# A change to a kernel

A Trainium2 kernel in raw Bass. Each change is traced through the code before it is run; then its result is given, and at the end why.

## The inputs

From the reference program:

~~~python
D_MODEL = 1024
BATCH = 1
SEQ = 512
DEPTH = 1
MEM_LEN = 256
D_MIX = D_MODEL
HEAD_DIM = 64
SG_WIDTH = D_MIX // 2
SG_GROUPS = SG_WIDTH // HEAD_DIM
SG_CHUNK = 128
NSA_WIDTH = D_MIX - SG_WIDTH
NSA_HEADS = NSA_WIDTH // HEAD_DIM
NSA_KV_HEADS = 2
NSA_GROUP = NSA_HEADS // NSA_KV_HEADS
KV_WIDTH = NSA_KV_HEADS * HEAD_DIM
N_BRANCH = 3
CMP_BLOCK = 32
CMP_STRIDE = 16
CMP_HIDDEN = 256
SLC_BLOCK = 64
SLC_TOPK = 16
WINDOW = 512
Q_BLOCK = 128
FORCE_SCORE = 1e4
IN_COLS = 2 * SG_WIDTH + NSA_WIDTH + 6 * KV_WIDTH + NSA_HEADS * N_BRANCH
MEM_HEADS = 4
MEM_HEAD_DIM = 128
D_FF = 4 * D_MODEL
EPS = 1e-6
DEPTH_2 = 2
CTX_LEN = 256
GRID_W = 64
BLOCK = 128
WINDOW_2 = 128
ROPE_BASE = 10000.0
NEG_INF = -1e30
H_A = 8
HKV_A = 2
G_A = H_A // HKV_A
HD_A = 64
SCALE_A = HD_A ** -0.5
H_B = 8
Q_LORA = 384
KV_LORA = 256
NOPE_B = 64
ROPE_B = 32
V_B = 64
SCALE_B = (NOPE_B + ROPE_B) ** -0.5
W_C = 512
CONV_K = 3
W_BRANCH = 512
D_IN = sum(IN_SIZES)
_drawn_inputs = setup_inputs
def setup_inputs(seed=0):
    out = dict(first_inputs(seed))
    for name, value in second_inputs(seed + 1).items():
        if name != "x":
            out[name + "_2"] = value
    return out
def setup_inputs(seed=0):
    import zlib
    import numpy as np
    out = dict(_drawn_inputs(seed))
    spreads = {}
    factors = {'sg_ln_g': 3.626,
     'sg_ln_b': 8.0,
     'q_norm_g': 4.827,
     'k_norm_g': 4.498,
     'cmp_b1': 4.65,
     'cmp_b2': 2.822,
     'norm_mem_g': 8.0,
     'mem_kv_norm_g': 8.0,
     'mem_q_norm_g': 8.0,
     'mem_k_norm_g': 8.0,
     'ctx_2': 3.513,
     'b_mod_2': 5.667,
     'g_post_2': 4.857,
     'sink_2': 8.0,
     'g_qa_2': 8.0,
     'w_qb_2': 3.324,
     'g_kva_2': 8.0}
    for name, (base, spread) in spreads.items():
        noise = np.random.default_rng([zlib.crc32(name.encode()), seed]).standard_normal(out[name].shape)
        drawn = base * np.exp(spread * noise) if base else spread * noise
        out[name] = jnp.asarray(drawn.astype(out[name].dtype))
    for name, factor in factors.items():
        out[name] = (out[name] * factor).astype(out[name].dtype)
    return out
~~~

## The kernel

This version passes the check below. Parts that the changes do not touch are left out, as marked.

~~~python
from contextlib import ExitStack
from dataclasses import dataclass
from typing import Any, Callable
import numpy as np
import concourse.bass as bass
from concourse import mybir
F32 = mybir.dt.float32
F32R = mybir.dt.float32r
BF16 = mybir.dt.bfloat16
ACT = mybir.ActivationFunctionType
ALU = mybir.AluOpType
AX = mybir.AxisListType
# ... lines 13 to 15 left out
NC = 256
NT = NX + NC
# ... lines 18 to 42 left out
    def done(self, name, *key):
        assert (name, *key) not in self.table, (name, key)
        home = HOME.get(name, name)
        self.count[home] = self.count.get(home, 0) + 1
        self.table[(name, *key)] = self.count[home]
        return self.sem(home), 1
# ... lines 49 to 52 left out
    def at(self, name, *key):
        return self.sem(HOME.get(name, name)), self.known[(name, *key)] if self.known else 1
class Ring:
    def __init__(self, n, known):
        self.order, self.free, self.where, self.known = list(range(n)), [()] * (n + 1), {}, known
# ... lines 58 to 62 left out
        before, self.free[i] = self.free[i], freed
# ... lines 64 to 70 left out
class Block:
# ... lines 72 to 81 left out
    def of(self, W):
# ... lines 83 to 86 left out
    rows, at = {}, [0, 0, 0]
# ... lines 88 to 99 left out
def const_arrays():
    p = np.arange(128)
    parts = []
# ... lines 103 to 115 left out
    rb = np.zeros((128, 96))
# ... lines 117 to 146 left out
def weight_blocks(I, C):
# ... lines 148 to 152 left out
    def cut(name, src, part=None, kt=8):
# ... lines 154 to 170 left out
    W = I["w_in"][0]
# ... lines 172 to 203 left out
    at = 12
# ... lines 205 to 217 left out
    for l in range(2):
        W = I["w_in_2"][l]
# ... lines 220 to 222 left out
        for half in range(2):
# ... lines 224 to 256 left out
def drain(steps):
    for _ in steps:
        pass
# ... lines 260 to 266 left out
def build(nc, I, C, out, known):
    ctx = ExitStack()
    with ctx:
        marks = Marks(nc, ctx, known and known["marks"])
        done, landed, at = marks.done, marks.landed, marks.at
        rings = {name: Ring(n, known and known[name]) for name, n in
                 (("ps", 4), ("sa", 4), ("sd", 3), ("rb", 2), ("rs", 4), ("sx", 2))}
        ps, sa, sd, rb, rs, sx = rings.values()
        blocks = weight_blocks(I, C)
        split = [b for b in blocks if b.split]
        of = {}
# ... lines 278 to 285 left out
        def sb(name, *shape, dt=F32, scope=ctx):
            return scope.enter_context(nc.sbuf_tensor(name, list(shape), dt))
        HH, HL = sb("HH", 128, 8, NT, dt=F32R), sb("HL", 128, 8, NT, dt=F32R)
# ... lines 289 to 292 left out
        SA = [sb(f"SA{i}", 128, NT) for i in range(4)]
        SD = [sb(f"SD{i}", 128, NT) for i in range(3)]
        with ExitStack() as sk:
            KVLl = sb("KVLl", 128, 2, NT, dt=F32R, scope=sk)
        RB = [sb(f"RB{i}", 128, NT) for i in range(2)]
        RS, GX = sb("RS", 128, 5, 8), sb("GX", 128, 8)
# ... lines 299 to 362 left out
        with ExitStack() as s2:
            AC, QS = [sb(f"AC{i}", 128, NT, scope=s2) for i in range(2)], sb("QS", 128, 8, scope=s2)
# ... lines 365 to 368 left out
        rows, _ = vec_layout()
# ... lines 370 to 378 left out
        def P(*key):
            return PS[ps[key]]
# ... lines 381 to 391 left out
        TURNS = {0: {"x": (0, NX, 0), "c": (NX, NC, 1)}, 1: {"x": (0, 256, 0), "c": (256, 256, 0)}}
        LATE = (4, 5, 6, 7, 0, 1, 2, 3)
        def beside(late, early):
            early = iter(early)
            for _ in late:
                next(early, None)
            drain(early)
        nts = (NT, NX)
        def unit(qk, span, parts, m, put, ready=(), gate=None, first=True, last=True, rowmask=False,
                 masks=(), sink=None, lies=None, factor=None, late=()):
# ... lines 402 to 432 left out
        def b_units(l, half):
            units = []
            for p in range(2):
                for n in range(nts[l] // 128):
                    for e in range(2):
# ... lines 438 to 442 left out
                        units.append(unit(qk, (128 * c0, 768),
                                          [(c * 128, 128, VB[:, c, i * 64:(i + 1) * 64]) for c in range(c0, 6)], 64, (h // 2, n),
                                          [("qr", l, half, i), ("kbr", l, half, i)],
                                          late=[("vb", l, half, 0), ("vb", l, half, 1)] if (p, n) == (0, 0) else [],
                                          factor=QN[:, n:n + 1]))
            return fresh(units)
        def a_units(l):
            units = []
            for p in range(4):
                for n in range(nts[l] // 128):
                    kvh = p // 2
                    for h in (2 * p, 2 * p + 1):
# ... lines 455 to 460 left out
                        parts = [(128 + 128 * c, 128, V(4 + c)) for c in range(2)]
                        wl = 0
                        if n < 4:
                            b0, b1 = max(0, n - 1), min(4, n + 2)
                            wl = (b1 - b0) * 128
# ... lines 466 to 476 left out
        class Attention:
# ... lines 478 to 495 left out
            def S(self, u):
# ... lines 497 to 516 left out
        class Pairs:
# ... lines 518 to 524 left out
            def S(self, u):
# ... lines 526 to 547 left out
        def tensor_program(pe):
            def slot(key, *freed):
                i, before = ps.take(key if isinstance(key, tuple) else (key,), *freed)
                for m in before:
                    pe.wait_ge(*at(*m))
                return PS[i]
            def whole(b):
                pe.wait_ge(*at("wl", b.s))
                return WH[b.s % NH], WL[b.s % NH]
# ... lines 557 to 559 left out
            def linear(name, x, width, freed, ready=None, parts=None, pace=0, after=None, cut=0, to=None):
                for b in of[name] if parts is None else [of[name][p] for p in parts]:
                    for c in range(0, b.cols, 128):
                        j, m = 2 * b.part + c // 128, min(128, b.cols - c)
                        n = width(j) if callable(width) else width
                        if pace:
                            yield
                        D = slot((to or name, j), *freed(j))
                        if c == 0:
                            wh, wl = whole(b)
                        for k in range(b.kt):
                            if pace and k and k % pace == 0:
                                yield
                            if ready is not None and j == 0:
                                for r in ready(k):
                                    pe.wait_ge(*at(*r))
                            xh, xl = x(k)
                            h, lo = wh[:, k, c:c + m], wl[:, k, c:c + m]
                            d = n if cut and k >= cut else 0
                            first, last = k in (0, cut), k in (b.kt - 1, cut - 1)
                            for o, w in cols_of(n):
                                pe.matmul(D[0:m, d + o:d + o + w], h, xh[:, o:o + w], start=first, stop=False)
                                pe.matmul(D[0:m, d + o:d + o + w], h, xl[:, o:o + w], start=False, stop=False)
                            for o, w in cols_of(n):
                                t = pe.matmul(D[0:m, d + o:d + o + w], lo, xh[:, o:o + w], start=False, stop=last)
                        t.then_inc(*done("lin", to or name, j))
                        if after is not None:
                            after(j)
            def linear_sides(name, tiles, n, freed, ready):
                b = of[name][0]
                Ds, (wh, wl) = {}, whole(b)
                for s, (o, w) in enumerate(cols_of(n)):
                    for j in range(tiles):
# ... lines 593 to 595 left out
                        for k in range(b.kt):
# ... lines 597 to 600 left out
                            xh, xl = HH[:, k, o:o + w], HL[:, k, o:o + w]
# ... lines 602 to 606 left out
            def linear_pair(name, x, n, freed, ready):
                b = of[name][0]
                Ds = [slot((name, j), *freed(j)) for j in range(2)]
                wh, wl = whole(b)
                for k in range(b.kt):
                    for r in ready(k):
                        pe.wait_ge(*at(*r))
                    xh, xl = x(k)
                    for j, D in enumerate(Ds):
                        h, lo = (w[:, k, 128 * j:128 * j + 128] for w in (wh, wl))
                        for o, w in cols_of(n):
                            pe.matmul(D[:, o:o + w], h, xh[:, o:o + w], start=k == 0, stop=False)
                            pe.matmul(D[:, o:o + w], h, xl[:, o:o + w], start=False, stop=False)
                        for o, w in cols_of(n):
                            t = pe.matmul(D[:, o:o + w], lo, xh[:, o:o + w], start=False, stop=k == b.kt - 1)
                        if k == b.kt - 1:
                            t.then_inc(*done("lin", name, j))
            def linear_tok(b, x, ready, ntok, *freed, pace=0):
                D = slot((b.name, b.part), *freed)
                wh, wl = whole(b)
                for i in range(ntok):
                    for k in range(8):
# ... lines 629 to 632 left out
                        xh, xl = (a[:, i * 128:(i + 1) * 128] for a in x(k))
                        to = D[:, i * 256:(i + 1) * 256]
# ... lines 635 to 650 left out
            def add_columns(D, c0, n, src, first, last):
                for c in range(n // 128):
                    t = pe.matmul(D[:, c0 + c:c0 + c + 1], src[:, c * 128:(c + 1) * 128], cm("ones")[:, 0:1],
                                  start=first and c == 0, stop=last,
                                  skip_group_check=True)
                return t
# ... lines 657 to 689 left out
            def soft(A, u):
                un, S = A.units[u], A.S(u)
# ... lines 692 to 702 left out
            def turn(A, u):
                parts, src = A.units[u]["parts"], A.pb(u)
# ... lines 705 to 808 left out
            def mod_step(i):
# ... lines 810 to 814 left out
                W = loaded(b)
# ... lines 816 to 867 left out
            def hidden(kv):
                D = slot(("cmph", kv), ("hpre", kv))
                pe.wait_ge(*at("fb", kv))
                for u in range(2):
                    W = loaded(of[f"cw{kv}"][u])
# ... lines 873 to 876 left out
            def second(kv):
# ... lines 878 to 887 left out
                W = loaded(of[f"cx{kv}"][0])
# ... lines 889 to 951 left out
            drain(linear("wo", hx(NX), NX, lambda j: [("xa", j)],
                         lambda k: [("hl_p", "am", k)] if k < 4 else [low("bt", k - 4)], cut=4,
                         after=lambda j: norm_between("bt", 4, j)))
# ... lines 955 to 959 left out
            drain(linear("mq", hx(NX), NX, lambda j: [("qmr", j)], lambda k: [low("n2", k)], after=norm_of_head))
# ... lines 961 to 970 left out
            drain(linear("mo", lambda k: (oh[:, k, :], ol[:, k, :]), NX, lambda j: [("xm", j)],
# ... lines 972 to 980 left out
            for g in range(4):
                for h in range(4):
                    drain(linear(f"f{g}", hx(NX), NX, lambda j: [("fr", g, j)], (lambda k: [low("n3", k)]) if g == 0 else None, [h],
                                 after=(lambda j: norm_between("n3", 8, j)) if g == 0 else None))
                    mod_next()
                for h in range(4):
                    drain(linear(f"e{g}", lambda k: (FH[:, k, :], FL[:, k, :]), NX, lambda j: [("xf", g, j)],
# ... lines 988 to 990 left out
            for l in range(2):
# ... lines 992 to 997 left out
                def rope(key, *freed):
                    return slot(("rope", l, *key), *freed)
                queries = lambda j: [("qll", l, j)]
                if l == 0:
                    linear_pair("ql0", hx(NT), nt, queries, ready)
                    drain(linear("ql0", hx(NT), nt, queries, parts=[1]))
                    def query_sums(j):
                        if j == 0:
# ... lines 1006 to 1012 stand in the diff
                    next(tile)
                    next(tile)
                    spread_columns("o0c", NC)
                    spread_columns("h1c", NC)
# ... lines 1017 to 1023 stand in the diff
                D = rope(("k",), ("rt", l, "k"))
                pe.wait_ge(*at("kl", l))
                pe.matmul(D[0:96, 0:512], cm("rotB")[0:96, :], KL[0:96, 0:512], start=True, stop=True).then_inc(*done("rot", l, "k"))
                for half in range(2):
                    ps.order = [0, 1, 2, 3]
                    b = of[f"wqb{l}"][half]
                    wh, wl = (b.of(w) for w in whole(b))
                    for i in range(4):
                        D = slot(("qb", l, half, i), ("qbc", l, half, i))
                        for k in range(3):
                            if half + i == 0:
                                pe.wait_ge(*at("qll", l, k))
                            h, lo = wh[:, k, i * 96:(i + 1) * 96], wl[:, k, i * 96:(i + 1) * 96]
# ... lines 1037 to 1044 left out
                    b = of[f"wkvb{l}"][half]
                    wh, wl = (b.of(w) for w in whole(b))
# ... lines 1047 to 1062 left out
                    for g in range(2):
                        D = slot(("vb", l, half, g), ("vb", l, half, g))
                        for i in range(3):
                            to, tok = D[:, i * 256:(i + 1) * 256], slice((3 * g + i) * 128, (3 * g + i + 1) * 128)
# ... lines 1067 to 1072 left out
                def merge(b):
                    drain(linear(f"z{b}{l}", hx(NT), nt, lambda j: [("zm", b, l, j)]))
                    for u in range(4):
                        drain(linear(f"g{b}{l}", hx(NT), nt, lambda j: [("gate", b, l, j)], parts=[u]))
                        drain(linear(f"b{b}{l}", lambda k: (YH[:, k, 0:nt], YL[:, k, 0:nt]), nt, lambda j: [("mm", b, l, j)],
                                     lambda k: [("yl", b, l, k)], [u]))
                merge(1)
                def turn_tile(j):
# ... lines 1081 to 1083 left out
                    pe.matmul(D[:, 0:512], cm("rotA"), SA[sa[src]][:, 0:512], start=True, stop=True).then_inc(*done("rot", l, *key))
# ... lines 1085 to 1090 left out
                ps.order = [0, 1, 2, 3]
                for i, _ in enumerate(linear(f"kq{l}", hx(NT), lambda j: nt if 0 < j < 5 else NT,
# ... lines 1093 to 1097 left out
                drain(linear(f"cc{l}", hx(NT), nt, lambda j: [("cc_", l, j)]))
                drain(linear(f"uc{l}", hx(NT), nt, lambda j: [("uc_", l, j)]))
                drain(linear(f"bc{l}", hx(NT), nt, lambda j: [("bc_", l, j)]))
                merge(2)
                def half(side):
                    o, n, _ = TURNS[l][side]
                    return lambda k: (HH[:, k, o:o + n], HL[:, k, o:o + n])
# ... lines 1105 to 1126 stand in the diff
                    ps.order = [0, 1]
                def turn_out(side, h):
                    for i in (0, 1) if side == "x" else (2, 3):
                        ps.order = [{("x", 0): 3, ("x", 1): 2, ("c", 0): h, ("c", 1): 3 - h}[side, i % 2]]
                        D = slot(("out", h, i), ("out_a" if i % 2 == 0 else "out_d", h, i))
                        for f in range(4):
                            if i % 2 == 0:
                                pe.wait_ge(*at("xt_d" if f == 3 else "xt_p", 1, side, 4 * h + f))
                            t = pe.transpose(D[:, f * 128:(f + 1) * 128], XTc[:, 4 * h + f, i * 128:(i + 1) * 128], cm("ident"))
                        t.then_inc(*done("tr", "out", h, i))
# ... lines 1137 to 1147 stand in the diff
                    elif j == 5:
                        spread_columns("o1x", 256)
# ... lines 1150 to 1160 stand in the diff
                turn_out("c", h)
        def scalar_program(act):
            def taken(ring, bufs, key, *freed):
                i, before = ring.take(key, *freed)
                for m in before:
                    act.wait_ge(*at(*m))
                return bufs[i]
            def split_hi(s):
# ... lines 1169 to 1172 left out
                act.activation(b.of(WH[s % NH]), b.of(WB[b.n % NW]), ACT.Copy).then_inc(*done("wh", s))
            def begin(name, part=0):
                for s in lead[of[name][part].n]:
                    split_hi(s)
            def sq(N, f, src, ready, freed=None, k1=128, last=None):
                n = src.shape[-1]
                if N in ("x", "bt", "mq1") and f == 0:
                    D = RB[rb.pin(N, 2)[0]]
                elif f == 0 and freed is not None:
                    D = taken(rb, RB, N, freed)
# ... lines 1183 to 1187 left out
                act.activation(D[0:k1, 0:n], src, ACT.Square).then_inc(*done("sq", N, f))
            def root(N, n, size, freed=None):
                w = n // 128
                D = RS[:, rs.pin(N, 4)[0], :] if N == "x" else taken(rs, [RS[:, i, :] for i in range(4)], N, ("nbc", N))
                act.wait_ge(*at("nsum", N))
                act.activation(D[:, 0:w], P("norm", N)[:, 0:w], ACT.Sqrt, bias=EP[:, 0:1], scale=1.0 / size).then_inc(*done("nroot", N))
            def root_wide(N, n, size):
                act.wait_ge(*at("nsum", N))
                act.activation(RB[rb[N]][:, 0:n], P("norm", N)[:, 0:n], ACT.Sqrt, bias=EP[:, 0:1], scale=1.0 / size).then_inc(*done("nroot", N))
# ... lines 1197 to 1204 left out
            def to_tok(name, j, m, n):
                D = taken(sa, SA, ("tok", name), ("tr", "tok", name))
                src = name if name == "gt" else {"v": "kv" + name[1:], "va": "kq" + name[2:]}[name.rstrip("01")]
                act.wait_ge(*at("lin", src, j))
# ... lines 1209 to 1214 left out
            def attend(A, after_put=None, fill=()):
                fill = iter(fill)
                for s in range(A.n + 4):
                    u = s - 3
                    if 0 <= u < A.n:
                        parts = A.units[u]["parts"]
# ... lines 1221 to 1249 left out
            def attend_pairs(A, after_put, fill):
                fill = iter(fill)
                for s in range(A.steps + 3):
# ... lines 1253 to 1260 left out
                    if 0 <= s - 2 < A.steps:
                        u = 2 * s - 4
                        parts = A.units[u]["parts"]
# ... lines 1264 to 1469 left out
            def high(g, j):
                act.wait_ge(*at("fsq", g, j))
                if g and j == 0:
                    act.wait_ge(*at("lin", f"e{g - 1}", 7))
                act.activation(FH[:, j, :], SD[sd["f", g, j]][:, 0:512], ACT.Copy).then_inc(*done("fh", g, j))
# ... lines 1475 to 1500 left out
            for l in range(2):
# ... lines 1502 to 1505 left out
                for f in range(8) if l == 0 else ():
                    D = SD[sd["hn", f"h{l}", f]]
# ... lines 1508 to 1518 left out
                    if f == 1:
                        begin(f"ql{l}")
                if l == 0:
# ... lines 1522 to 1529 stand in the diff
                    if j == 2:
                        if l == 1:
                            out_roots("c")
                        begin(f"ql{l}", 1)
                        if l == 1:
                            inputs = next_high("c")
                            for _ in range(4):
                                next(inputs)
                    act.wait_ge(*at("lin", f"ql{l}", j))
                    act.activation(QLh[:, j, 0:nt], P(f"ql{l}", j)[:, 0:nt], ACT.Copy, scale=LS[:, 2, j:j + 1]).then_inc(*done("qlh", l, j))
                    sq(f"qn{l}", j, P(f"ql{l}", j)[:, 0:nt], ("lin", f"ql{l}", j), ("nsum", f"qn{l}"))
# ... lines 1541 to 1546 left out
                for j in range(2):
                    if j % 2:
                        act.wait_ge(*at("lin", f"kvl{l}", j))
                        act.activation(KVL[:, j, :], P(f"kvl{l}", j)[:, 0:NT], ACT.Copy).then_inc(*done("kvr_a", l, j))
                    sq(f"kvn{l}", j, KVL[:, j, :], ("kvr_a" if j % 2 else "kvr_d", l, j), ("nsum", f"kvn{l}"))
                    if j == 0:
                        act.wait_ge(*at("nsum", f"qn{l}"))
# ... lines 1554 to 1557 left out
                act.wait_ge(*at("lin", f"kr{l}", 0))
# ... lines 1559 to 1616 left out
                def q_in(j):
                    D = taken(sa, SA, ("qa", l, j), ("ql", l, 2 * j + 1))
                    act.wait_ge(*at("lin", f"kq{l}", j + 1))
# ... lines 1620 to 1622 left out
                act.wait_ge(*at("lin", f"kq{l}", 0))
# ... lines 1624 to 1649 left out
                for j in range(4):
                    if j % 2 == 0:
                        begin(f"cc{l}", j // 2)
                    act.wait_ge(*at("lin", f"cc{l}", j))
# ... lines 1654 to 1662 left out
                act.wait_ge(*at("ml_p", l, 6))
                act.wait_ge(*at("ml_d", l, 7))
                act.dma_start(XTc[:, :, :], XD[:, :, :]).then_inc(*landed("unspill", l + 1))
                N = f"o{l}"
                act.activation(TL[:, :], EP[:, :], ACT.Sqrt)
                def out_tile(side, i, j):
# ... lines 1669 to 1682 stand in the diff
                    n = TURNS[0][side][1]
                    H = f"h1{side}"
                    root(f"o0{side}", n, 1024)
                    D = taken(rs, [RS[:, i, :] for i in range(4)], H, ("nbc", H))
                    act.wait_ge(*at("uv", side, 3))
                    act.activation(D[:, 0:n // 128], D[:, 0:n // 128], ACT.Sqrt, bias=EP[:, 0:1], scale=1.0 / 1024).then_inc(*done("nroot", H))
                def next_high(side):
                    o, n, s_ = TURNS[0][side]
                    H = f"h1{side}"
                    for f in range(8):
                        D, shift = SD[sd["hn", H, f]], MOD[:, 1, f, s_:s_ + 1]
                        if f in LOW_IN_POOL:
                            act.wait_ge(*at("hm", H, f))
                            act.activation(D[:, 0:n], D[:, 0:n], ACT.Identity, bias=shift).then_inc(*done("hb", H, f))
                            act.wait_ge(*at("hb", H, f))
                            act.activation(HH[:, f, o:o + n], D[:, 0:n], ACT.Copy).then_inc(*done("hh", H, f))
                        else:
                            act.wait_ge(*at("hn", H, f))
                            act.activation(HH[:, f, o:o + n], D[:, 0:n], ACT.Identity, bias=shift).then_inc(*done("hh", H, f))
                        if side == "c" and f % 2:
                            act.wait_ge(*at("xt_p", 0, "x", f))
# ... lines 1704 to 1722 stand in the diff
                            yield
                        for h in range(2):
                            yield
                            yield
                            act.wait_ge(*at("tr", "out", h, 0))
                            act.activation(ot[:, 0, h * 512:(h + 1) * 512], P("out", h, 0)[:, 0:512], ACT.Copy).then_inc(*done("out_a", h, 0))
                for j in range(8):
# ... lines 1730 to 1736 stand in the diff
                act.activation(ot[:, 2, h * 512:(h + 1) * 512], P("out", h, 2)[:, 0:512], ACT.Copy).then_inc(*done("out_a", h, 2))
        def vector_program(dve):
            def taken(key, *freed):
                i, before = sd.take(key, *freed)
                for m in before:
                    dve.wait_ge(*at(*m))
                return SD[i]
            def begin(name, part=0):
                for s in lead[of[name][part].n]:
                    split_lo(s)
            def split_lo(s):
                b = split[s]
                dve.wait_ge(*at("wh", s))
                dve.tensor_tensor(b.of(WL[s % NH]), b.of(WB[b.n % NW]), b.of(WH[s % NH]).bitcast(F32), ALU.subtract).then_inc(*done("wl", s))
# ... lines 1751 to 1753 left out
            def inverse_wide(N, n):
                dve.wait_ge(*at("nroot", N))
                dve.reciprocal(RB[rb[N]][:, 0:n], RB[rb[N]][:, 0:n]).then_inc(*done("nrec", N))
# ... lines 1757 to 1793 left out
            def attend(A, fill=()):
                fill = iter(fill)
                for s in range(A.n + 4):
# ... lines 1797 to 1830 left out
                    if 0 <= u < A.n:
                        parts = A.units[u]["parts"]
# ... lines 1833 to 1846 left out
            def attend_pairs(A, fill):
                fill = iter(fill)
                for s in range(A.steps + 3):
# ... lines 1850 to 1869 left out
                    if 0 <= s - 2 < A.steps:
                        u = 2 * s - 3
                        parts = A.units[u]["parts"]
# ... lines 1873 to 1969 left out
            def blocks_of(kv):
                for h in range(2):
                    for e in range(2):
                        src = kcraw[h * 64:h * 64 + 64, kv, :].rearrange("p (n j e) -> p n j e", e=2, j=8)
                        for hh in range(2):
                            to = Fb[e * 64:e * 64 + 64, 8 * hh:8 * hh + 8, h * 31:h * 31 + 31]
# ... lines 1976 to 2193 left out
            for g in range(4):
# ... lines 2195 to 2205 left out
                for j in range(8):
                    if j % 2 == 0:
                        begin(f"e{g}", j // 2)
                    dve.wait_ge(*at("lin", f"e{g}", j))
# ... lines 2210 to 2220 left out
            for l in range(2):
# ... lines 2222 to 2230 left out
                def low_parts(f):
                    for N, o, n, s_ in sides:
                        dve.wait_ge(*at("hh", N, f))
                        dve.scalar_tensor_tensor(HL[:, f, o:o + n], SD[sd["hn", f"h{l}", f]][:, o:o + n], MOD[:, l, f, s_:s_ + 1],
                                                 HH[:, f, o:o + n].bitcast(F32), ALU.add, ALU.subtract).then_inc(*done("hl_d", N, f))
                for f in range(8) if l == 0 else ():
                    dve.wait_ge(*at("xf", 3, 7))
                    D = taken(("hn", f"h{l}", f), ("hl_p", f"h{l}", f) if f in LOW_IN_POOL else ("hl_d", f"h{l}c", f))
# ... lines 2239 to 2241 left out
                    if f and f - 1 not in LOW_IN_POOL:
                        low_parts(f - 1)
# ... lines 2244 to 2251 stand in the diff
                dve.tensor_scalar(LS[:, 2, 0:3], VC[:, r // 128, r % 128:r % 128 + 3], SC_B, None, ALU.mult).then_inc(*done("gqa", l))
                dve.wait_ge(*at("gqa", l))
                for j in range(3):
                    if j == 2:
                        if l == 1:
                            next_sums("c")
                        begin(f"ql{l}", 1)
                        if l == 1:
                            inputs = next_inputs("c")
                            for _ in range(4):
                                next(inputs)
                    dve.wait_ge(*at("sq", f"qn{l}", j))
                    dve.scalar_tensor_tensor(QLl[:, j, 0:nt], P(f"ql{l}", j)[:, 0:nt], LS[:, 2, j:j + 1], QLh[:, j, 0:nt].bitcast(F32),
# ... lines 2265 to 2269 left out
                dve.wait_ge(*at("lin", f"kvl{l}", 0))
# ... lines 2271 to 2293 left out
                def m_low(j):
                    dve.wait_ge(*at("mh", l, j))
                    dve.tensor_tensor(HL[:, j, 0:nt], M[:, j, 0:nt], HH[:, j, 0:nt].bitcast(F32), ALU.subtract).then_inc(*done("ml_d", l, j))
# ... lines 2297 to 2357 left out
                dve.wait_ge(*at("lin", f"b0{l}", 7))
# ... lines 2359 to 2361 left out
                for j in range(4):
# ... lines 2363 to 2365 left out
                    dve.wait_ge(*at("lin", f"uc{l}", j))
# ... lines 2367 to 2379 left out
                for j in range(4):
# ... lines 2381 to 2383 left out
                    dve.wait_ge(*at("lin", f"bc{l}", j))
                    dve.tensor_tensor(Y[:, j, 0:nt], Y[:, j, 0:nt], P(f"bc{l}", j)[:, 0:nt], ALU.mult).then_inc(*done("bc_", l, j))
                merge(2)
                m_low(7)
                N = f"o{l}"
# ... lines 2389 to 2398 stand in the diff
                    o, n, _ = TURNS[0][side]
                    N, H, w, c = f"o0{side}", f"h1{side}", n // 128, o // 128
                    inverse(N, w)
                    E, r, q = P("norm", H), RS[:, rs[N], 0:w], QS[:, c:c + w]
                    dve.wait_ge(*at("nrec", N))
                    dve.wait_ge(*at("nsum", H))
                    dve.tensor_tensor(q, E[:, 0:w], r, ALU.mult).then_inc(*done("uv", side, 0))
                    dve.wait_ge(*at("uv", side, 0))
                    dve.scalar_tensor_tensor(q, E[:, 6:6 + w], 2.0, q, ALU.mult, ALU.add).then_inc(*done("uv", side, 1))
# ... lines 2408 to 2410 left out
                    dve.tensor_tensor(RS[:, rs[H], 0:w], HS[:, c:c + w], q, ALU.add).then_inc(*done("uv", side, 3))
                    inverse(H, w)
                def next_inputs(side):
                    o, n, s_ = TURNS[0][side]
                    N, H = f"o0{side}", f"h1{side}"
                    def normed(f):
                        X = OT[:, f, o:o + n]
                        dve.tensor_tensor(X, X, P("norm", N)[:, 0:n], ALU.mult).then_inc(*done("on", 0, side, f))
                    def low_part(f):
                        dve.wait_ge(*at("hh", H, f))
                        dve.scalar_tensor_tensor(HL[:, f, o:o + n], SD[sd["hn", H, f]][:, 0:n], MOD[:, 1, f, s_:s_ + 1],
                                                 HH[:, f, o:o + n].bitcast(F32), ALU.add, ALU.subtract).then_inc(*done("hl_d", H, f))
                    dve.wait_ge(*at("nbc", N))
                    normed(0)
                    normed(1)
                    for f in range(8):
                        if f < 6:
                            normed(f + 2)
                        if f == 0:
                            dve.wait_ge(*at("nbc", H))
                        dve.wait_ge(*at("xt_p", 0, side, f))
                        D = taken(("hn", H, f), next_low(side, f))
                        dve.scalar_tensor_tensor(D[:, 0:n], XTc[:, f, o:o + n], GM[:, 1, 0, f, s_:s_ + 1], P("norm", H)[:, 0:n], ALU.mult, ALU.mult
                                                 ).then_inc(*done("hm" if f in LOW_IN_POOL else "hn", H, f))
                        if f and f - 1 not in LOW_IN_POOL:
                            low_part(f - 1)
# ... lines 2437 to 2450 stand in the diff
                    X = OT[:, f, o:o + n]
                    dve.tensor_tensor(X, X, P("norm", f"o1{side}")[:, 0:n], ALU.mult).then_inc(*done("on", 1, side, f))
# ... lines 2453 to 2455 left out
                def turned_back(h, i):
                    dve.wait_ge(*at("tr", "out", h, i))
# ... lines 2458 to 2466 stand in the diff
                        dve.wait_ge(*at("nbc", "o1x"))
                        dve.wait_ge(*at("unspill", 2))
                        for f in range(4):
                            last_part("x", f)
                        yield
                        for f in range(4, 8):
                            last_part("x", f)
                        yield
                        for h in range(2):
                            yield
                            yield
                            turned_back(h, 1)
                for j in range(8):
                    if j % 2 == 0 and j < 6:
                        begin(f"o{l}", j // 2)
                    if l == 0:
                        if j == 3:
# ... lines 2484 to 2490 stand in the diff
                last_part("c", f)
            for h in range(2):
                turned_back(h, 3)
        def gpsimd_program(pool):
            def add_sq(N, f, n, k1=128, acc=None):
                acc = (RB[rb[N]] if acc is None else acc)[0:k1, 0:n]
                pool.wait_ge(*at("sq", N, f))
                if f > 1:
                    pool.wait_ge(*at("nadd", N, f - 1))
                pool.tensor_tensor(acc, acc, SA[sa[N, f]][0:k1, 0:n], ALU.add).then_inc(*done("nadd", N, f))
            def low_half(N, f, lo, hi):
                n = lo.shape[-1]
                pool.wait_ge(*at("hh", N, f))
                pool.tensor_tensor(lo, SD[sd["hn", N, f]][:, 0:n], hi.bitcast(F32), ALU.subtract).then_inc(*done("hl_p", N, f))
# ... lines 2505 to 2615 left out
            def next_inputs(side):
                o, n, _ = TURNS[0][side]
                H = f"h1{side}"
                residual(0, side, 0)
                residual(0, side, 1)
                for f in range(8):
                    if f < 6:
                        residual(0, side, f + 2)
                    if f in LOW_IN_POOL:
                        pool.wait_ge(*at("hh", H, f))
                        pool.tensor_tensor(HL[:, f, o:o + n], SD[sd["hn", H, f]][:, 0:n], HH[:, f, o:o + n].bitcast(F32), ALU.subtract
                                           ).then_inc(*done("hl_p", H, f))
                    yield
            for l in range(2):
# ... lines 2630 to 2634 left out
                if l == 1:
                    drain(next_inputs("c"))
# ... lines 2637 to 2648 left out
                def m_low(j):
                    pool.wait_ge(*at("mh", l, j))
                    pool.tensor_tensor(HL[:, j, 0:nt], M[:, j, 0:nt], HH[:, j, 0:nt].bitcast(F32), ALU.subtract).then_inc(*done("ml_p", l, j))
                def merge(b):
                    for j in range(4):
                        pool.wait_ge(*at("yh", b, l, j))
                        pool.tensor_tensor(YL[:, j, 0:nt], SA[sa["z", b, l, j]][:, 0:nt], YH[:, j, 0:nt].bitcast(F32), ALU.subtract
                                           ).then_inc(*done("yl", b, l, j))
                    if b != 1:
                        for j in range(8):
# ... lines 2659 to 2662 left out
                            pool.tensor_tensor(M[:, j, 0:nt], M[:, j, 0:nt], SA[sa["g", b, l, j]][:, 0:nt], ALU.add).then_inc(*done("macc", b, l, j))
                merge(1)
                attend(att[f"a{l}"])
                merge(0)
# ... lines 2667 to 2673 stand in the diff
                            o = TURNS[0][side][0]
                            add_sq(f"oo{side}", i, n, acc=AC[1][:, o:o + n])
                def late_tiles():
                    for i in range(8):
                        tile_sums("c", i)
                        yield
                def early_steps():
                    yield
                    if l == 0:
                        yield from next_inputs("x")
                    else:
                        pool.wait_ge(*at("unspill", 2))
                        for f in (0, 1, 2):
                            residual(1, "x", f)
                        yield
                        for f in (4, 5, 6):
# ... lines 2690 to 2696 stand in the diff
            def load(b):
                for dst, src in b.loads(WB[b.n % NW]):
# ... lines 2699 to 2725 left out
            for b in blocks[1:]:
                if b.n >= NW:
                    before = blocks[b.n - NW]
                    if before.split:
                        sp.wait_ge(*at("wl", before.s))
# ... lines 2731 to 2763 left out
    arrays, I, C = {}, {}, {}
# ... lines 2765 to 2767 left out
        I[name] = nc.dram_tensor(f"in_{name}_dram", a.shape, mybir.dt.from_np(a.dtype), kind="ExternalInput").ap()
# ... lines 2769 to 2779 left out
    arrays, I, C, out = declare(nc, inputs)
# ... lines 2781 to 2783 left out
~~~

## The check

Each version is built for the chip and then run in the instruction-level simulator with its race detector on. The run must end, and the outputs must be finite and agree with the reference within bounds. A version can fail by a data race, a semaphore race, a deadlock, NaN or inf, wrong values, a read of memory that it has not written, or a refusal by the build. The simulator fills memory that was never written with NaN and refuses most reads of bytes that still belong to an earlier tile. The race detector takes semaphore waits and drains, with what follows from them, as order. Queue order serves between TensorE's matmuls and transposes, except in the row-tile case below; on another engine it does not order a compute instruction's write after an earlier compute instruction's read, whatever the distance. It also counts as data races, when nothing orders them, two engines on one PSUM bank and 32-partition quadrant, reads included; two matmuls from different row tiles of one tiling mode into one bank and quadrant; and two Pool instructions in which different Q7 cores both read or both write the same 16 partitions, the cores being counted from each operand's start partition. A wait on an engine's compute instruction covers its earlier compute instructions. Most reads of SBUF or PSUM bytes last written under another tensor's name are refused, padding included.

## Change 1, to the kernel above

~~~diff
--- before.py
+++ after.py
@@ -1006,7 +1006,7 @@
                             sum_columns("qn0", 3, nt, ("qroot", 0))
                     drain(linear("kvl0", hx(NT), NT, lambda j: [("kvr_a" if j % 2 else "kvr_d", 0, j)], after=query_sums))
                 else:
-                    ps.order = [0, 1]
+                    ps.order = [2, 3]
                     linear_pair("ql1", hx(NT), nt, queries, lambda k: [next_low("x", k)])
                     out_sums("c")
                     tile = linear("ql1", hx(NT), nt, queries, parts=[1], pace=4)
@@ -1017,7 +1017,7 @@
                     drain(tile)
                     linear_sides("kvl1", 2, NT, lambda j: [("kvr_a" if j % 2 else "kvr_d", 1, j)],
                                  lambda s, k: [next_low("c", k)] if s else [])
-                    ps.order = [2, 0, 3, 1]
+                    ps.order = [0, 2, 1, 3]
                     sum_columns("qn1", 3, nt, ("qroot", 1))
                 drain(linear(f"kr{l}", hx(NT), NT, lambda j: [("kl", l)]))
                 sum_columns(f"kvn{l}", 2, NT, ("kvn", l, 1))
@@ -1105,22 +1105,16 @@
                 def out_sums(side):
                     o, n, _ = TURNS[0][side]
                     N, H, Q = f"o0{side}", f"h1{side}", f"oo{side}"
-                    ps.order = [2, 3]
+                    ps.order = [2, 3] if side == "x" else [0, 1]
                     D = slot(("norm", N), ("on", 0, side, 7))
-                    pe.wait_ge(*at("nadd", N, 6))
-                    add_columns(D, 0, n, RB[rb[N]], True, False)
+                    pe.wait_ge(*at("nadd", N, 7))
+                    add_columns(D, 0, n, RB[rb[N]], True, True).then_inc(*done("nsum", N))
                     E = slot(("norm", H), ("hn", H, 7))
-                    pe.wait_ge(*at("nadd", Q, 6))
-                    add_columns(E, 0, n, AC[1][:, o:o + n], True, False)
-                    pe.wait_ge(*at("cross", side, 6, "sum"))
-                    add_columns(E, 6, n, AC[0][:, o:o + n], False, False)
-                    pe.wait_ge(*at("sq", N, 7))
-                    add_columns(D, 0, n, SA[sa[N, 7]], False, True).then_inc(*done("nsum", N))
-                    pe.wait_ge(*at("cross", side, 7))
-                    add_columns(E, 6, n, SD[sd["cross", side, 7]], False, True)
-                    pe.wait_ge(*at("sq", Q, 7))
-                    add_columns(E, 0, n, SA[sa[Q, 7]], False, True).then_inc(*done("nsum", H))
-                    ps.order = [0, 1]
+                    pe.wait_ge(*at("cross", side, 7, "sum"))
+                    add_columns(E, 6, n, AC[0][:, o:o + n], True, True)
+                    pe.wait_ge(*at("nadd", Q, 7))
+                    add_columns(E, 0, n, AC[1][:, o:o + n], False, True).then_inc(*done("nsum", H))
+                    ps.order = [0, 1] if side == "x" else [2, 3]
                 def last_sums(side):
                     ps.order = [2]
                     sum_columns_late(f"o1{side}", 8, 256, ("on", 1, side, 7))
@@ -1137,11 +1131,10 @@
                     ps.order = [0, 1]
                 def between(j):
                     if l == 0:
-                        if j == 4:
+                        if j == 5:
                             out_sums("x")
-                        elif j == 5:
+                        elif j == 6:
                             spread_columns("o0x", NX)
-                        elif j == 6:
                             spread_columns("h1x", NX)
                     elif j == 4:
                         last_sums("x")
@@ -1150,11 +1143,24 @@
                     elif j in (1, 3):
                         turn_out("x", j // 2)
                 ps.order = [0, 1]
-                drain(linear(f"o{l}", half("x"), TURNS[l]["x"][1], lambda j: [("ot_a", l, "x", j)],
-                             lambda k: [("ml_d" if k % 2 else "ml_p", l, k)]))
-                freed = lambda j: [("ot_a", l, "c", j)]
-                drain(linear(f"o{l}", half("c"), 256, freed, parts=[2, 3], after=between, to=f"o{l}c"))
-                drain(linear(f"o{l}c", half("c"), 256, freed, after=between))
+                linear_pair(f"o{l}", half("x"), TURNS[l]["x"][1], lambda j: [("ot_a", l, "x", j)],
+                            lambda k: [("ml_d" if k % 2 else "ml_p", l, k)])
+                drain(linear(f"o{l}", half("x"), TURNS[l]["x"][1], lambda j: [("ot_a", l, "x", j)], parts=[1, 2, 3]))
+                for i, j in enumerate(LATE):
+                    b = of[f"o{l}" if i < 4 else f"o{l}c"][j // 2]
+                    if i % 4 == 0:
+                        ps.order = [i // 4]
+                        D = slot(("late", l, i // 4), ("ot_a", l, "c", LATE[i + 3]))
+                    if i % 2 == 0:
+                        wh, wl = whole(b)
+                    to, c = D[:, 256 * (i % 4):256 * (i % 4) + 256], 128 * (j % 2)
+                    for k in range(8):
+                        xh, xl = half("c")(k)
+                        pe.matmul(to, wh[:, k, c:c + 128], xh, start=k == 0, stop=False)
+                        pe.matmul(to, wh[:, k, c:c + 128], xl, start=False, stop=False)
+                        t = pe.matmul(to, wl[:, k, c:c + 128], xh, start=False, stop=k == 7)
+                    t.then_inc(*done("lin", f"o{l}c", j))
+                    between(j)
             last_sums("c")
             spread_columns("o1c", 256)
             for h in range(2):
@@ -1522,8 +1528,6 @@
                     act.wait_ge(*at("spill", 1))
                     act.wait_ge(*at("hl_d", "h0c", 7))
                     act.dma_start(RPb[64:96, :, :], C["crope_b"]).then_inc(*landed("rpb", l))
-                else:
-                    begin("ql1")
                 act.wait_ge(*at("gqa", l))
                 inputs = iter(())
                 for j in range(3):
@@ -1669,14 +1673,14 @@
                     o, n, s_ = TURNS[l][side]
                     N = f"o{l}{side}"
                     name = f"o{l}" if side == "x" else f"o{l}c"
-                    act.wait_ge(*at("lin", name, j))
-                    D = taken(rb, RB, N, ("nsum", N)) if i == 0 else taken(sa, SA, (N, i), ("nsum", N) if i == 7 else ("nadd", N, i))
-                    src = P(name, j)[:, 0:n]
+                    act.wait_ge(*at("lin", name, j if side == "x" else LATE[i | 1]))
+                    D = taken(rb, RB, N, ("nsum", N)) if i == 0 else taken(sa, SA, (N, i), ("nadd", N, i) if l == 0 or i < 7 else ("nsum", N))
+                    src = P(name, j)[:, 0:n] if side == "x" else P("late", l, i // 4)[:, 256 * (i % 4):256 * (i % 4) + 256]
                     act.activation(D[:, 0:n], src, ACT.Square, scale=0.5).then_inc(*done("sq", N, i))
                     act.activation(OT[:, j, o:o + n], src, ACT.Copy, scale=GM[:, l, 1, j, s_:s_ + 1]).then_inc(*done("ot_a", l, side, j))
                     if l == 0:
                         Q, H = f"oo{side}", f"h1{side}"
-                        D = AC[1][:, o:o + n] if i == 0 else taken(sa, SA, (Q, i), ("nsum", H) if i == 7 else ("nadd", Q, i))[:, 0:n]
+                        D = AC[1][:, o:o + n] if i == 0 else taken(sa, SA, (Q, i), ("nadd", Q, i))[:, 0:n]
                         act.wait_ge(*at("ot_a", 0, side, j))
                         act.activation(D, OT[:, j, o:o + n], ACT.Square).then_inc(*done("sq", Q, i))
                 def out_roots(side):
@@ -1704,19 +1708,25 @@
                             act.wait_ge(*at("xt_p", 0, "c", f))
                             act.dma_start(XD[:, f - 1:f + 1, :], XTc[:, f - 1:f + 1, :]).then_inc(*landed("spill", 2, *([] if f == 7 else [f])))
                         yield
+                def late_weights(i):
+                    if i == 1:
+                        begin(f"o{l}", 3)
+                    elif i % 2 and i < 7:
+                        begin(f"o{l}c", i // 2 - 1)
                 def late_tiles():
                     for i, j in enumerate(LATE):
                         out_tile("c", i, j)
-                        if i == 1:
-                            begin(f"o{l}", 3)
-                        elif i % 2 and i < 7:
-                            begin(f"o{l}c", i // 2 - 1)
+                        if l:
+                            late_weights(i)
                         yield
                 def early_steps():
                     if l == 0:
+                        yield
                         out_roots("x")
-                        yield
-                        yield from next_high("x")
+                        late_weights(1)
+                        for f, _ in enumerate(next_high("x")):
+                            if f in (1, 3):
+                                late_weights(f + 2)
                     else:
                         root("o1x", 256, 1024)
                         for _ in range(3):
@@ -1730,7 +1740,12 @@
                     if j % 2 == 0 and j < 6:
                         begin(f"o{l}", j // 2)
                     out_tile("x", j, j)
-                beside(late_tiles(), early_steps())
+                if l == 0:
+                    drain(early_steps())
+                    begin("ql1")
+                    drain(late_tiles())
+                else:
+                    beside(late_tiles(), early_steps())
             root("o1c", 256, 1024)
             for h in range(2):
                 act.wait_ge(*at("tr", "out", h, 2))
@@ -2244,8 +2259,8 @@
                 def clear_keys():
                     dve.wait_ge(*at("spill", l + 1))
                     dve.memset(KL[:, :], 0.0).then_inc(*done("klz", l))
-                begin(f"ql{l}")
                 if l == 0:
+                    begin("ql0")
                     low_parts(7)
                     clear_keys()
                 r = rows["g_qa"] + 3 * l
@@ -2389,10 +2404,10 @@
                 def cross(side, i, j):
                     o, n, _ = TURNS[0][side]
                     S = AC[0][:, o:o + n]
-                    D = S if i == 0 else taken(("cross", side, i), ("nsum", f"h1{side}") if i == 7 else ("cross", side, i, "sum"))[:, 0:n]
+                    D = S if i == 0 else taken(("cross", side, i), ("cross", side, i, "sum"))[:, 0:n]
                     dve.wait_ge(*at("ot_a", 0, side, j))
                     dve.tensor_tensor(D, XTc[:, j, o:o + n], OT[:, j, o:o + n], ALU.mult).then_inc(*done("cross", side, i))
-                    if 0 < i < 7:
+                    if i:
                         dve.wait_ge(*at("cross", side, i))
                         dve.tensor_tensor(S, S, D, ALU.add).then_inc(*done("cross", side, i, "sum"))
                 def next_sums(side):
@@ -2437,14 +2452,17 @@
                         if f == 7:
                             low_part(7)
                         yield
+                def late_weights(i):
+                    if i == 1:
+                        begin(f"o{l}", 3)
+                    elif i % 2 and i < 7:
+                        begin(f"o{l}c", i // 2 - 1)
                 def late_tiles():
                     for i, j in enumerate(LATE):
                         if l == 0:
                             cross("c", i, j)
-                        if i == 1:
-                            begin(f"o{l}", 3)
-                        elif i % 2 and i < 7:
-                            begin(f"o{l}c", i // 2 - 1)
+                        else:
+                            late_weights(i)
                         yield
                 def last_part(side, f):
                     o, n, _ = TURNS[1][side]
@@ -2458,9 +2476,12 @@
                     dve.tensor_copy(ot[:, i, h * 512:(h + 1) * 512], P("out", h, i)[:, 0:512]).then_inc(*done("out_d", h, i))
                 def early_steps():
                     if l == 0:
+                        yield
                         next_sums("x")
-                        yield
-                        yield from next_inputs("x")
+                        late_weights(1)
+                        for f, _ in enumerate(next_inputs("x")):
+                            if f in (1, 3):
+                                late_weights(f + 2)
                     else:
                         inverse("o1x", 2)
                         yield
@@ -2484,7 +2505,12 @@
                             dve.wait_ge(*at("unspill", l + 1))
                         for f in {3: (0, 1), 4: (2, 3), 5: (4, 5), 6: (6,), 7: (7,)}.get(j, ()):
                             cross("x", f, f)
-                beside(late_tiles(), early_steps())
+                if l == 0:
+                    drain(early_steps())
+                    begin("ql1")
+                    drain(late_tiles())
+                else:
+                    beside(late_tiles(), early_steps())
             inverse("o1c", 2)
             dve.wait_ge(*at("nbc", "o1c"))
             for f in range(8):
@@ -2667,7 +2693,7 @@
                 merge(2)
                 m_low(6)
                 def tile_sums(side, i):
-                    if 0 < i < 7:
+                    if 0 < i < 8 - l:
                         n = TURNS[l][side][1]
                         add_sq(f"o{l}{side}", i, n)
                         if l == 0:
@@ -2690,7 +2716,11 @@
                             residual(1, "x", f)
                 for i in range(8):
                     tile_sums("x", i)
-                beside(late_tiles(), early_steps())
+                if l == 0:
+                    drain(early_steps())
+                    drain(late_tiles())
+                else:
+                    beside(late_tiles(), early_steps())
             for f in (0, 1, 2, 4, 5, 6):
                 residual(1, "c", f)
         def sync_program(sp):
~~~

### Trace

1. The hunks in order.
- PE, l==1 start: `ps.order` goes to `[2, 3]` for ql1 and `[0, 2, 1, 3]` before `qn1`.
- PE `out_sums`: "c" takes slots 0, 1. It waits on `nadd` 7 and `cross 7 sum`. E's columns 6.. are written first with `start`.
- PE `between`: `out_sums("x")` moves to j==5, both spreads to j==6.
- PE out projection: `linear_pair` for tiles 0, 1. The eight late tiles are packed four per PS slot, 256 fp32 columns each, under `("late", l, 0/1)` in slots 0 and 1.
- ACT: `begin("ql1")` moves. `out_tile` "c" waits on `LATE[i | 1]` and reads `P("late", ...)`. For l==0 the early steps run in full before the late tiles, and `late_weights` moves into them.
- DVE: same reordering; `cross` adds tile 7.
- Pool: `tile_sums` adds tile 7 for l==0; same reordering.

2. Banks of the late slots. 256 fp32 is 1 KiB, so i=0,1 fill the slot's first 2 KiB bank and i=2,3 the second. The passing `vb` already writes 768 columns. Column 1023 is also reached by "wo" with `cut=4`, `d = n`, n=512, so the slot holds 1024 columns. Bank alignment of PS is left out.
- The Trainium skill, "PSUM — Partial Sum Buffer", says a first matmul clears written-bits over the bank but leaves the data. Tile i=1's `start=k == 0` comes after tile 0's whole group, so tile 0's sums survive.
- ACT reads tile i after `LATE[i | 1]`: i=0,1 after j=5, i=2,3 after j=7, i=4,5 after j=1, i=6,7 after j=3. Each read starts after the last PE write to that bank, and PE then writes only the other bank or the other slot. DVE `cross` reads OT, not PSUM. No two engines meet on these banks.

3. Slot reuse, l==0.
- `("late",0,0)` takes slot 0 and waits on an `ot_a x` mark.
- `out_sums("x")` takes 2 and 3, then sets order `[0, 1]`. At i=4, `ps.order = [1]` gives slot 1.
- ql1's pair takes 2 and 3, freed by `("on",0,"x",7)` and `("hn","h1x",7)`, both in DVE's early steps.
- `out_sums("c")` takes 0 and 1, freed by `ot_a c 7` and `ot_a c 3`. Those Copies are ACT's last PSUM reads of each slot, and they cover the Squares before them.
- Order then returns to `[2, 3]`, the mirror of the old arrangement.

4. Slot reuse, l==1.
- `last_sums("x")` sets `[2]` at j==4 with D already held. At i=4 the order becomes `[1]`.
- `turn_out("x")` uses 3 and 2.
- `turn_out("c", h)` uses h and 3−h. Slots 0 and 1 wait on `ot_a 1 c 7` and `ot_a 1 c 3`, both done before the `root("o1c")` line on ACT.

5. `out_sums` arithmetic. For x, n=512 gives columns 6..9 for cross and 0..3 for squares. `start=first and c == 0` clears the bank's bits once, at column 6. Columns 7..9 and 0..3 find clear bits and overwrite. DVE reads `E[:, 0:w]` and `E[:, 6:6 + w]` after `nsum H`, which is on the last matmul. Tile 7 now arrives through `0 < i < 8 - l` in Pool and `if i:` in DVE. Its freed marks `("nadd", N, 7)`, `("nadd", Q, 7)` and `("cross", side, 7, "sum")` exist for l==0. For l==1 tile 7 keeps `("nsum", N)`. The sums are complete.

6. Can the l==0 reordering deadlock on weights? PE runs i=0 (o0 part 2, begun at x tile j=4), i=1, then `out_sums("x")`, whose inputs precede every early step.
- At i=2, `whole(o0[3])` needs what the `begin` lead has split. ACT runs `out_roots("x")`, which needs `nsum` from j==5, then `late_weights(1)`. DVE runs `next_sums` and then `late_weights(1)`.
- Spreads follow j==6. `nbc` then releases `next_inputs("x")`.
- `late_weights(3)` and `(5)` come at f=1 and f=3, after the spreads, and feed i=6 and ql1.
- Every PE need is produced by a step that depends only on earlier PE work. No cycle shows.

7. WH/WL reuse. The printed `split_hi` line overwrites `WH[s % NH]`; its wait lines (1169–1172), `NH` and `lead` are left out. Under the old order `begin(o0c, 0)` followed ACT's wait on `lin o0c 7`, and `begin(o0c, 1)` the wait on `lin o0c 1`. Under the new order they follow `hm h1x 1` and `hm h1x 3`, which imply PE through j==6. `begin("ql1")` follows `hn h1x 7`, which also implies PE through j==6, whereas before it followed all of ACT's late tiles. If `split_hi` carries no wait of its own on PE's last read of the evicted block, these writes could overtake late matmuls. If it waits on that read, the marks waited on (j=7, 1, 3) are reachable by step 6. The printed lines do not decide this.

8. Is HH/HL overwritten while PE still reads it? For l==0, `next_high("x")` writes `HH[:, f, 0:512]`, and late tiles read columns 512..767, so the two are disjoint. PE's x reads precede `nbc`. `next_high("c")` follows ACT's late tiles, which waited on `lin o0c 3`. DVE's HL writes wait on `hh`, which carries that order.

9. Rings.
- `rb` has 2 slots. `o0x` is freed by `nsum o0x`, early. `o0c` is taken later.
- `sa` late tiles are freed by Pool's `nadd`. Pool reaches its late tiles after `next_inputs("x")`, which needs `hh` from ACT's early steps, already issued.
- `sd`: the `hn h1x` slots are freed by `next_low`, and the `cross c` slots by DVE's own sum, which `taken` waits on.
- AC[0] and AC[1] columns 512.. are disjoint from the x columns that PE reads.

10. Same-engine neighbours.
- `S = S + D` at i=7 waits on `cross 7`, a later DVE instruction than sum 6, which covers sum 6.
- `add_sq` waits on `nadd f-1`. At f=1 for "c" it reads `RB` and `AC[1]`, written by `sq 0`, covered by the wait on `sq 1`.
- `OT[:, j, 512:768]` is written after `lin o0c`, as before.
- DVE late `cross` reads XTc columns 512.., while Pool's residual for "c" waits on `on`, which DVE issues later.

11. `linear_pair` for `o{l}`. `ready(k)` is waited on for every k. It takes slots 0 and 1 under order `[0, 1]`, with marks `lin o j` for j=0,1. `parts=[1, 2, 3]` gives j=2..7 with no duplicate mark. The old `linear` waited only at j==0, so the coverage is the same.

12. Weighing. The printed lines show no certain fault. The riskiest new printed access is ACT's read of a shared late bank, closed by `act.wait_ge(*at("lin", name, ... LATE[i | 1]))`. The open points are the earlier `begin` calls of step 7, with a possible race on WH/WL, and the ring rotation in left-out lines. The version is expected to pass, with a data race as the next most likely outcome.

Verdict before the run: it passes the check (chance of passing: 66 in 100).

### Result

The version passed the check. It also gave the right result on a Trainium2 chip.

## Why change 1 passed

A near version failed with a data race:

~~~text
PsumBankConflict: PSUM bank conflict (core 0): Activation READ(PS0) and the earlier PE WRITE(PS0) both use PSUM bank 0, partitions 0-31, and nothing orders them: the earlier instruction is PE instruction #12312 and engine Activation is only synchronized with PE instructions through #12295.
Prior Instruction I-23639 :  PE Matmult out=[dt.float32@PS0_set+256:[[1024, 128], [1, 256]]] in=[dt.float32r@HH_set+3328:[[6144, 128], [1, 256]], dt.float32r@WH0_set+1152:[[2048, 128], [1, 128]]] start_tensor_calc=False stop_tensor_calc=False tile_size=(128, 128) tile_position=(0, 0) 
[cut]
~~~

From that version to this one:

~~~diff
--- before.py
+++ after.py
@@ -1674,5 +1674,5 @@
                     N = f"o{l}{side}"
                     name = f"o{l}" if side == "x" else f"o{l}c"
-                    act.wait_ge(*at("lin", name, j))
+                    act.wait_ge(*at("lin", name, j if side == "x" else LATE[i | 1]))
                     D = taken(rb, RB, N, ("nsum", N)) if i == 0 else taken(sa, SA, (N, i), ("nadd", N, i) if l == 0 or i < 7 else ("nsum", N))
                     src = P(name, j)[:, 0:n] if side == "x" else P("late", l, i // 4)[:, 256 * (i % 4):256 * (i % 4) + 256]
~~~

The late tiles share PSUM banks. `D[:, 256 * (i % 4):256 * (i % 4) + 256]` puts two 256-column fp32 tiles (1 KiB each) into one 2 KiB bank. The deciding rule comes from the check: two engines on one bank and quadrant must be ordered. The Trainium skill, "PSUM — Partial Sum Buffer", states that such accesses collide on trn2 even on disjoint columns. The wait `at("lin", name, j if side == "x" else LATE[i | 1])` holds ScalarE until both tiles of a bank are written: j=5, 7, 1, 3.

The near version waited only on `at("lin", name, j)`. The message places the PE write. `PS0_set+256` is tile i=1 in bank 0. `WH0_set+1152` is 4·256+128, so k=4 and c=128, an odd j, here j=5. `HH_set+3328` is 4·768+256, so o=256, the "c" side of l==1. The ScalarE read is likely tile i=0 (j=4), columns 0..255, released by its own mark while PE wrote tile 5 beside it. Before the change the plain wait sufficed, because `linear` took a slot per tile. Why l==0 raised no report first is not settled by the printed lines. The near version on a chip: not run.

The trace in hindsight. Step 2 decided it: it paired the tiles by bank and found the wait on `LATE[i | 1]`, the line whose absence produced the near version's conflict. Step 2 inferred a slot of 1024 columns and left bank alignment open; the message's `[[1024, 128], [1, 256]]` and "bank 0" for `PS0_set+256` support both. Step 7 rested on left-out lines (`split_hi`'s waits, `NH`, `lead`). The pass settles that the race detector found the earlier `begin` calls ordered against PE's reads of WH and WL, though the ordering lines remain unprinted. Steps 3, 4, 6 and 9 leaned on the left-out `Ring.take` or `lead`; the run ended without deadlock or race.

To carry over. When a change packs several matmul outputs into one PSUM tile, map each output to its 2 KiB bank. Then check that another engine's read is ordered with every TensorE write to that bank and quadrant, not only after the write of its own columns.
